# A change to a kernel

A Trainium2 kernel in Tile. Each change is traced through the code before it is run; then its result is given, and at the end why.

## The inputs

From the reference program:

~~~python
D_MODEL = 2048
BATCH = 1
SEQ = 512
DEPTH = 1
N_MEM = 256
EXPAND = 2
D_MIX = EXPAND * D_MODEL
N_GROUPS = 4
D_GROUP = D_MIX // N_GROUPS
CONV_WIDTH = 31
SHORT_CONV_WIDTH = 3
HYENA_ORDER = 2
HYENA_DIRS = 2
HYENA_BANDS = 16
HYENA_EMB = 1 + 2 * HYENA_BANDS
HYENA_FFN = 64
HYENA_FAST_DECAY = -math.log(1e-2) / 0.3
HYENA_SLOW_DECAY = -math.log(1e-2) / 1.5
MEM_HEADS = 4
MEM_HEAD_DIM = D_GROUP // MEM_HEADS
N_IN = 2 * D_GROUP + D_GROUP + (HYENA_ORDER + 1) * D_GROUP + D_GROUP + D_MIX
EPS = 1e-6
kernel_name = "hybrid_conv_fourier_hyena_memattn_encoder"
_drawn_inputs = setup_inputs
def setup_inputs(seed: int = 0) -> dict:
    key = jax.random.key(seed)
    ks = iter(jax.random.split(key, 40))
    f32 = jnp.float32
    def nrm(shape, scale):
        return scale * jax.random.normal(next(ks), shape, f32)
    def gain(shape):
        return 1.0 + nrm(shape, 0.05)
    G = D_GROUP
    decay_base = jnp.linspace(HYENA_SLOW_DECAY, HYENA_FAST_DECAY, G, dtype=f32)
    return {
        "x": nrm((BATCH, SEQ, D_MODEL), 1.0),
        "mem": nrm((BATCH, N_MEM, D_MODEL), 1.0),
        "positions": jnp.arange(SEQ, dtype=jnp.int32),
        "mem_norm_g": gain((D_MODEL,)),
        "pre_norm_g": gain((DEPTH, D_MODEL)),
        "post_norm_g": gain((DEPTH, D_MODEL)),
        "w_in": nrm((DEPTH, D_MODEL, N_IN), D_MODEL ** -0.5),
        "conv_dw_w": nrm((DEPTH, CONV_WIDTH, G), CONV_WIDTH ** -0.5),
        "conv_dw_b": nrm((DEPTH, G), 0.02),
        "conv_ln_g": gain((DEPTH, G)),
        "conv_ln_b": nrm((DEPTH, G), 0.02),
        "conv_pw_w": nrm((DEPTH, G, G), G ** -0.5),
        "conv_pw_b": nrm((DEPTH, G), 0.02),
        "fnet_w": nrm((DEPTH, G, G), G ** -0.5),
        "fnet_b": nrm((DEPTH, G), 0.02),
        "hy_short_w": nrm((DEPTH, SHORT_CONV_WIDTH, 3 * G), SHORT_CONV_WIDTH ** -0.5),
        "hy_short_b": nrm((DEPTH, 3 * G), 0.02),
        "hy_fw1": nrm((DEPTH, HYENA_EMB, HYENA_FFN), HYENA_EMB ** -0.5),
        "hy_fb1": nrm((DEPTH, HYENA_FFN), 0.1),
        "hy_freq1": gain((DEPTH, HYENA_FFN)),
        "hy_fw2": nrm((DEPTH, HYENA_FFN, HYENA_FFN), HYENA_FFN ** -0.5),
        "hy_fb2": nrm((DEPTH, HYENA_FFN), 0.1),
        "hy_freq2": gain((DEPTH, HYENA_FFN)),
        "hy_fw3": nrm((DEPTH, HYENA_FFN, HYENA_ORDER * HYENA_DIRS * G), HYENA_FFN ** -0.5),
        "hy_decay": decay_base * (1.0 + nrm((DEPTH, HYENA_ORDER, HYENA_DIRS, G), 0.1)),
        "hy_skip": nrm((DEPTH, HYENA_ORDER, G), 0.5),
        "mem_wk": nrm((DEPTH, D_MODEL, G), D_MODEL ** -0.5),
        "mem_wv": nrm((DEPTH, D_MODEL, G), D_MODEL ** -0.5),
        "group_norm_g": gain((DEPTH, D_MIX)),
        "w_out": nrm((DEPTH, D_MIX, D_MODEL), D_MIX ** -0.5),
    }
def setup_inputs(seed=0):
    import zlib
    import numpy as np
    out = dict(_drawn_inputs(seed))
    spreads = {}
    factors = {'conv_dw_b': 4.332,
     'conv_ln_g': 8.849,
     'conv_ln_b': 22.35,
     'conv_pw_b': 15.351,
     'fnet_b': 5.454,
     'hy_freq1': 3.427,
     'hy_freq2': 4.387,
     'hy_short_b': 3.517}
    for name, (base, spread) in spreads.items():
        noise = np.random.default_rng([zlib.crc32(name.encode()), seed]).standard_normal(out[name].shape)
        drawn = base * np.exp(spread * noise) if base else spread * noise
        out[name] = __import__('jax').numpy.asarray(drawn.astype(out[name].dtype))
    for name, factor in factors.items():
        out[name] = (out[name] * factor).astype(out[name].dtype)
    return out
~~~

## The kernel

This version passes the check below. Parts that the changes do not touch are left out, as marked.

~~~python
import math
from contextlib import ExitStack
import numpy as np
import concourse.bass as bass
import concourse.tile as tile
from concourse import mybir
from concourse.masks import make_identity
from concourse._compat import with_exitstack
F32 = mybir.dt.float32
F32R = mybir.dt.float32r
I32 = mybir.dt.int32
AF = mybir.ActivationFunctionType
ALU = mybir.AluOpType
AX = mybir.AxisListType
PSUM = bass.MemoryType.PSUM
DRAM = bass.MemoryType.DRAM
P = 128
L = 512
D = 2048
G = 1024
NM = 256
KD = D // P
CT = G // P
W31 = 31
PARS = (("small", 8), ("sh_b", 24), ("sh_w", 72), ("skip", 16), ("conv_b", 8), ("conv_w", 248), ("grp_g", 32), ("ln_g", 8), ("ln_b", 8), ("pw_b", 8), ("fn_b", 8))
NPAR = sum(n for _, n in PARS)
CONV1 = (0, 2, 4, 6)
EPS = 1e-6
MAGIC = 12582912.0
# ... lines 30 to 34 left out
def encoder_kernel(ctx: ExitStack, tc: tile.TileContext, a: dict, out: bass.AP):
    nc = tc.nc
    act, dve, pool, pe, sp = nc.scalar, nc.vector, nc.gpsimd, nc.tensor, nc.sync
    mul, add, sub = ALU.mult, ALU.add, ALU.subtract
    cst = ctx.enter_context(tc.tile_pool(name="cst", bufs=1))
    xgp = ctx.enter_context(tc.tile_pool(name="xgp", bufs=1))
    stg = ctx.enter_context(tc.tile_pool(name="stg", bufs=3))
    yp = ctx.enter_context(tc.tile_pool(name="yp", bufs=1))
    psf = ctx.enter_context(tc.tile_pool(name="psf", bufs=2, space=PSUM))
    psg = ctx.enter_context(tc.tile_pool(name="psg", bufs=6, space=PSUM))
    drm = ctx.enter_context(tc.tile_pool(name="drm", bufs=1, space=DRAM))
    kdm = drm.tile([P, CT, 256], F32, tag="kdm", name="kdm")
    vdm = drm.tile([P, 2, 1024], F32, tag="vdm", name="vdm")
    qdm = drm.tile([P, CT, 512], F32, tag="qdm", name="qdm")
    uid = [0]
    def nm(s):
        uid[0] += 1
        return f"{s}_{uid[0]}"
    def pf():
        return psf.tile([P, 512], F32, tag="pf", name=nm("pf"))
    def pg():
        return psg.tile([P, 512], F32, tag="pg", name=nm("pg"))
    def ytile(i, dt=F32):
        return yp.tile([P, 4, 512], dt, tag=f"y{i}", name=nm(f"y{i}"))
    def split(h, l, src, scale=None):
        if scale is None:
            act.activation(h, src, AF.Copy)
            dve.tensor_tensor(l, src, h, op=sub)
        else:
            act.activation(h, src, AF.Copy, scale=scale)
            dve.scalar_tensor_tensor(l, src, scale, h, op0=mul, op1=sub)
    def load(src, n=1024):
        raw = stg.tile([P, 1024], F32, tag="raw", name=nm("raw"))
        sp.dma_start(raw[:, :n], src)
        return raw
    def wsplit(src, n=512):
        h = stg.tile([P, 512], F32R, tag="wh", name=nm("wh"))
        l = stg.tile([P, 512], F32R, tag="wl", name=nm("wl"))
        split(h[:, :n], l[:, :n], src)
        return h, l
    def mm3(ps, wh, wl, xh, xl, start, stop):
        pe.matmul(ps, wh, xh, start=start, stop=False)
        pe.matmul(ps, wh, xl, start=False, stop=False)
        pe.matmul(ps, wl, xh, start=False, stop=stop)
    xts = [ytile(4 + i) for i in range(4)]
    norm_g = cst.tile([P, 2, KD], F32, tag="norm_g", name="norm_g")
    sp.dma_start(norm_g, a["norm_g"])
    mem_g, pre_g = norm_g[:, 0, :], norm_g[:, 1, :]
    par = cst.tile([P, NPAR], F32, tag="par", name="par")
    off = 0
    pv = {}
    for n_, w_ in PARS:
        pv[n_] = par[:, off:off + w_]
        off += w_
    conv_w = pv["conv_w"].rearrange("p (c t) -> p c t", c=CT)
    sh_w = pv["sh_w"].rearrange("p (c t) -> p c t", t=3)
    skip = pv["skip"].rearrange("p (o c) -> p o c", o=2)
    conv_b, ln_g, ln_b, pw_b, fn_b, sh_b, grp_g, small = (pv[n_] for n_ in ("conv_b", "ln_g", "ln_b", "pw_b", "fn_b", "sh_b", "grp_g", "small"))
    ident = cst.tile([P, P], F32, tag="ident", name="ident")
    make_identity(nc, ident)
    ones = cst.tile([P, P], F32, tag="ones", name="ones")
    dve.memset(ones, 1.0)
    epsc = cst.tile([P, 1], F32, tag="epsc", name="epsc")
    dve.memset(epsc, EPS)
    def rstd_of(pn, n, scale):
        r = cst.tile([P, 4], F32, tag="rstd", name=nm("rstd"), bufs=2)[:, 0:n]
        act.activation(r, pn, AF.Sqrt, bias=epsc, scale=scale)
        dve.reciprocal(r, r)
        return r
    def spread(dst, r, n, bank=None):
        pbc = (bank or pg)()
        for j in range(n):
            d = cst.tile([P, P], F32, tag="diag", name=nm("diag"), bufs=2)
# ... lines 108 to 110 left out
    def column_sums(pn, src, n, first, last):
        for j in range(n):
            pe.matmul(pn[:, j:j + 1], src[:, P * j:P * j + P], ones[:, 0:1], start=first and j == 0, stop=last and j == n - 1)
    hH = xgp.tile([P, KD, 512], F32R, tag="hH", name="hH")
    hL = xgp.tile([P, KD, 512], F32R, tag="hL", name="hL")
    h2s = cst.tile([P, 512], F32R, tag="rsg", name="h2s")
    w0 = ctx.enter_context(ExitStack())
    wp = w0.enter_context(tc.tile_pool(name="wx", bufs=2))
    def wt(tag, shape=(P, 512), dt=F32, bufs=2):
        return wp.tile(list(shape), dt, tag=tag, name=nm(tag), bufs=bufs)
# ... lines 121 to 124 left out
    cnt = [0]
    def mem_tile(k, stats):
        i = cnt[0] % 4
        cnt[0] += 1
        mt = ma[:, i // 2, 256 * (i % 2):256 * (i % 2) + 256]
        sp.dma_start(mt, a["memT"][:, k, :])
        mh, ml = mb[:, 2 * i, :], mb[:, 2 * i + 1, :]
        split(mh, ml, mt, mem_g[:, k:k + 1])
        if stats:
            if k == 0:
                act.activation(macc, mt, AF.Square)
            else:
                sq = wt("msq", (P, 256))
                act.activation(sq, mt, AF.Square)
                pool.tensor_tensor(macc, sq, macc, op=add)
        return mh, ml
    def mem_keys(k, mh, ml, raw):
        for hf in range(2):
            wh, wl = wsplit(raw[:, 512 * hf:512 * hf + 512])
            for m in range(4):
                s = slice(P * m, P * m + P)
                c = 4 * hf + m
                mm3(psk[c // 2][:, 256 * (c % 2):256 * (c % 2) + 256], wh[:, s], wl[:, s], mh, ml, k == 0 and c % 2 == 0, k == KD - 1 and c % 2 == 1)
    def mem_values(hf, mh, ml, raw, first, last):
        wh, wl = wsplit(raw)
        for m in range(2):
            s = slice(P * m, P * m + P)
            mm3(psv[hf][m], mh[:, s], ml[:, s], wh, wl, first, last)
    def mem_store(dst, ps, i):
        t = ma[:, 2 + i % 2, :]
        act.activation(t, ps, AF.Copy)
        sp.dma_start(dst, t)
# ... lines 157 to 177 left out
    negt = cst.tile([P, 4], F32, tag="negt", name="negt")
    def filter_net():
# ... lines 180 to 205 left out
        act.activation(h2t[64:], h2[64:], AF.Copy)
        dve.tensor_tensor(h2s[64:], h2[64:], h2t[64:], op=sub)
    psk = [pg() for _ in range(4)]
    psv = [[pg(), pg()], None]
    for k in range(8):
        mh, ml = mem_tile(k, True)
        raw = load(a["wk"][k])
        mem_keys(k, mh, ml, raw)
        raw = load(a["wv"][k][:, 0:512], 512)
        sp.dma_start(xts[k // 2][:, 2 * (k % 2):2 * (k % 2) + 2, :], a["xT"][:, 2 * k:2 * k + 2, :])
        mem_values(0, mh, ml, raw[:, 0:512], k == 0, False)
        if k == 1:
            filter_net()
        for i in range(2):
            x_ = xts[k // 2][:, 2 * (k % 2) + i, :]
            if k == 0 and i == 0:
                act.activation(xacc, x_, AF.Square)
            else:
                sq = wt("sq")
                act.activation(sq, x_, AF.Square)
                pool.tensor_tensor(xacc, sq, xacc, op=add)
    def project(b):
        ps = pf()
        for c in range(2):
            raw = load(a["w_std"][b, :, 1024 * c:1024 * c + 1024])
            for hf in range(2):
                wh, wl = wsplit(raw[:, 512 * hf:512 * hf + 512])
                for kk in range(4):
                    k = 8 * c + 4 * hf + kk
                    s = slice(P * kk, P * kk + P)
                    mm3(ps, wh[:, s], wl[:, s], hH[:, k, :], hL[:, k, :], k == 0, k == KD - 1)
        return ps
    cinv = cst.tile([P, 2, CT], F32, tag="cinv", name="cinv")
    kdr = [[drm.tile([P, 2, 4, 256], F32, tag=f"kd{cb}{o}", name=f"kd{cb}{o}") for o in range(2)] for cb in range(4)]
    pn = pf()
    column_sums(pn, xacc, 4, True, True)
    rs = wt("rs", bufs=1)
    spread(rs, rstd_of(pn[:, 0:4], 4, 1.0 / D), 4, pf)
    psv[1] = [pf(), pf()]
    for k in range(KD):
        hk = wt("hk")
        dve.scalar_tensor_tensor(hk, xts[k // 4][:, k % 4, :], pre_g[:, k:k + 1], rs, op0=mul, op1=mul)
        split(hH[:, k, :], hL[:, k, :], hk)
        if k % 2 == 0:
            kk = 8 + k // 2
            mh, ml = mem_tile(kk, True)
            raw = load(a["wk"][kk])
            mem_keys(kk, mh, ml, raw)
            raw = load(a["wv"][kk])
            for hf in range(2):
                mem_values(hf, mh, ml, raw[:, 512 * hf:512 * hf + 512], hf == 1 and kk == 8, hf == 0 and kk == KD - 1)
    for c in range(4):
        mem_store(kdm[:, 2 * c:2 * c + 2, :].rearrange("p a b -> p (a b)"), psk[c], c)
    for m in range(2):
        mem_store(vdm[:, m, 0:512], psv[0][m], m)
    rm = cst.tile([P, 2], F32, tag="rm", name="rm")
    pn = pg()
    column_sums(pn, macc, 2, True, True)
    dve.tensor_copy(rm, rstd_of(pn[:, 0:2], 2, 1.0 / D))
    for k in range(8):
        mh, ml = mem_tile(k, False)
        raw = load(a["wv"][k][:, 512:1024], 512)
        mem_values(1, mh, ml, raw[:, 0:512], False, k == 7)
    for m in range(2):
        mem_store(vdm[:, m, 512:1024], psv[1][m], m)
    w0.close()
    wv = ctx.enter_context(ExitStack())
    vxp = wv.enter_context(tc.tile_pool(name="vxp", bufs=1))
    w0 = ctx.enter_context(ExitStack())
    wp = w0.enter_context(tc.tile_pool(name="wp0", bufs=2))
    tabH = ytile(0, F32R).rearrange("p a b -> p (a b)")
    tabL = ytile(1, F32R).rearrange("p a b -> p (a b)")
    for i in range(2):
        raw = load(a["etab"][:, 1024 * i:1024 * i + 1024])
        for hf in range(2):
            s = slice(1024 * i + 512 * hf, 1024 * i + 512 * hf + 512)
            split(tabH[:, s], tabL[:, s], raw[:, 512 * hf:512 * hf + 512])
    n2 = cst.tile([P, 2, CT], F32, tag="n2", name="n2")
    pk = ytile(6)
    py = ytile(7)
    def filter_piece(cb, o, fh, fl, adec):
        abH = ytile(4 - 2 * o, F32R)
        abL = ytile(5 - 2 * o, F32R)
        acc = py[:, o, :]
        for jt in range(4):
            ps = pg()
            pe.matmul(ps, h2s[:, P * jt:P * jt + P], fh, start=True, stop=False)
            pe.matmul(ps, h2s[:, P * jt:P * jt + P], fl, start=False, stop=True)
            ex = wt("ex")
            act.activation(ex, adec, AF.Exp, scale=negt[:, jt:jt + 1])
            ft = wt("ft")
            dve.tensor_tensor(ft, ps, ex, op=mul)
            if jt == 0:
                dve.memset(ft[0:1, 256:512], 0.0)
            ab = wt("ab")
            dve.tensor_tensor(ab[:, :256], ft[:, :256], ft[:, 256:], op=add)
            dve.tensor_tensor(ab[:, 256:], ft[:, :256], ft[:, 256:], op=sub)
            if jt == 0:
                act.activation(acc, ft, AF.Square)
            else:
                sq = wt("fsq")
                act.activation(sq, ft, AF.Square)
                pool.tensor_tensor(acc, sq, acc, op=add)
            split(abH[:, jt, :], abL[:, jt, :], ab)
        for rt in range(2):
            pse, pso = pg(), pg()
            for par, pst in ((0, pse), (1, pso)):
                for cs in range(2):
                    for kt in range(2):
                        base = 1024 * cs + 512 * par + 256 * kt + P * rt
                        s = slice(base, base + P)
                        v = slice(256 * cs, 256 * cs + 256)
                        mm3(pst[:, v], tabH[:, s], tabL[:, s], abH[:, 2 * par + kt, v], abL[:, 2 * par + kt, v], kt == 0, kt == 1)
            sb = py[:, 2 + rt, :]
            act.activation(sb, pse, AF.Copy)
            kt_ = pk[:, 2 * rt:2 * rt + 2, :].rearrange("p a (c n) -> p (a c) n", c=2)
            sbv = sb.rearrange("p (c n) -> p c n", c=2)
            psv = pso.rearrange("p (c n) -> p c n", c=2)
            dve.tensor_tensor(kt_[:, 0::2, :], sbv, psv, op=add)
            dve.tensor_tensor(kt_[:, 1::2, :], sbv, psv, op=sub)
            sp.dma_start(kdr[cb][o][:, rt], kt_)
        pn = pg()
        for c in range(2):
            pe.matmul(pn[:, c:c + 1], acc[:, P * c:P * c + P], ones[:, 0:1], start=True, stop=False)
            pe.matmul(pn[:, c:c + 1], acc[:, 256 + P * c:256 + P * c + P], ones[:, 0:1], start=False, stop=True)
        dve.tensor_copy(n2[:, o, 2 * cb:2 * cb + 2], pn[:, 0:2])
    def query_early(i):
        ps = project(40 + i)
        t = cst.tile([P, 512], F32, tag="sgt", name=nm("sgt"))
        act.activation(t, ps, AF.Copy)
        sp.dma_start(qdm[:, i, :], t)
    for cb in range(4):
        for o in range(2):
            s = slice(512 * o, 512 * o + 512)
            rawf = wt("rawf")
            sp.dma_start(rawf[:64], a["fw3"][cb, :, s])
            sp.dma_start(rawf[64:], a["fw3"][cb, :, s])
            adec = wt("adec")
            sp.dma_start(adec, a["decay"][cb, s].partition_broadcast(P))
            dve.scalar_tensor_tensor(adec, adec, -1.0, adec, op0=mul, op1=ALU.max)
            fh = wt("fwH", dt=F32R)
            fl = wt("fwL", dt=F32R)
            split(fh, fl, rawf)
            filter_piece(cb, o, fh, fl, adec)
            if o == 1:
                query_early(cb)
    n2f = n2.rearrange("p a b -> p (a b)")
    cvf = cinv.rearrange("p a b -> p (a b)")
    act.activation(cvf, n2f, AF.Sqrt, bias=epsc)
    dve.reciprocal(cvf, cvf)
    dve.tensor_scalar(cvf, cvf, 1.0 / 1024.0, None, op0=mul)
    w0.close()
    def group_square(src, acc, sqt, first):
        if first:
            act.activation(acc, src, AF.Square)
        else:
            act.activation(sqt, src, AF.Square)
            pool.tensor_tensor(acc, sqt, acc, op=add)
    def channel_rstd(dst, acc):
        pn = pg()
        column_sums(pn, acc, 4, True, True)
        spread(dst, rstd_of(pn[:, 0:4], 4, 1.0 / G), 4)
    def sgtile():
        return cst.tile([P, 512], F32, tag="sgt", name=nm("sgt"))
    def group_norm(g, acc, tiles):
        r = cst.tile([P, 512], F32, tag="rsg", name=nm("rsg"))
        channel_rstd(r, acc)
        for ct in range(CT):
            y = tiles[ct // 4][:, ct % 4, :]
            dve.scalar_tensor_tensor(y, y, grp_g[:, CT * g + ct:CT * g + ct + 1], r, op0=mul, op1=mul)
    acch = [ytile(6), ytile(7)]
    csum = cst.tile([P, 512], F32, tag="gacc", name="csum", bufs=2)
    def conv_tile(ct, ub):
        pv = project(2 * ct)
        pg = project(2 * ct + 1)
        sg = sgtile()
        act.activation(sg, pg, AF.Sigmoid)
        u = ub[:, ct % 3, :]
        dve.tensor_tensor(u[:, 15:15 + L], pv, sg, op=mul)
        o = acch[ct // 4][:, ct % 4, :]
        act.activation(o, u[:, 0:L], AF.Identity, scale=conv_w[:, ct, 0:1], bias=conv_b[:, ct:ct + 1])
        for t in range(1, W31):
            dve.scalar_tensor_tensor(o, u[:, t:t + L], conv_w[:, ct, t:t + 1], o, op0=mul, op1=add)
        if ct == 1:
            pool.tensor_tensor(csum, o, acch[0][:, 0, :], op=add)
        elif ct > 1:
            pool.tensor_tensor(csum, o, csum, op=add)
    ub = yp.tile([P, 3, 544], F32, tag="y5", name="ubuf")
    dve.memset(ub, 0.0)
    mtab = yp.tile([P, 2, 2, 512], F32R, tag="y4", name="mtab")
    raw = load(a["mtab"])
    for i in range(2):
        split(mtab[:, 0, i, :], mtab[:, 1, i, :], raw[:, 512 * i:512 * i + 512])
    yC = [ytile(0), ytile(1)]
    kb = [ytile(2), ytile(3)]
    w1 = ctx.enter_context(ExitStack())
    wp = w1.enter_context(tc.tile_pool(name="wp1", bufs=2))
    def short(b, j):
        ps = project(b)
        t = vxp.tile([P, 512], F32, tag="vx", name=nm("vx"), bufs=5)
# ... lines 406 to 409 left out
    MH = [mtab[:, 0, i, :].rearrange("p (s r) -> p s r", s=2) for i in range(2)]
    ML = [mtab[:, 1, i, :].rearrange("p (s r) -> p s r", s=2) for i in range(2)]
    def long_conv(z, g, dst, o, ct):
        i = 2 * ct + o
        kt_ = kb[i % 3 // 2][:, 2 * (i % 3 % 2):2 * (i % 3 % 2) + 2, :].rearrange("p a b -> p (a b)").rearrange("p (r c n) -> p r c n", r=2, c=4)
        cs = slice(P * (ct % 2), P * (ct % 2) + P)
        for rt in range(2):
            sp.dma_start(kt_[:, rt], kdr[ct // 2][o][:, rt, :, cs])
        pq = wt("pq")
        dve.tensor_tensor(pq[:, 0:256], z[:, 0::2], z[:, 511::-2], op=add)
        dve.tensor_tensor(pq[:, 256:512], z[:, 0::2], z[:, 511::-2], op=sub)
        pt = pg()
        for st in range(2):
            for f in range(2):
                pe.transpose(pt[:, 256 * st + P * f:256 * st + P * f + P], pq[:, 256 * f + P * st:256 * f + P * st + P], ident)
        tH = wt("tH", dt=F32R)
        tL = wt("tL", dt=F32R)
        split(tH, tL, pt)
        tHv = tH.rearrange("p (s f n) -> p s f n", s=2, f=2)
        tLv = tL.rearrange("p (s f n) -> p s f n", s=2, f=2)
        pu, px = pg(), pg()
        for m, pst in ((0, pu), (1, px)):
            for rt in range(2):
                o_ = pst[:, 256 * rt:256 * rt + 256]
                for st in range(2):
                    s = slice(P * rt, P * rt + P)
                    if m == 0:
                        xh, xl = tHv[:, st], tLv[:, st]
                    else:
                        xh, xl = tHv[:, st, ::-1, :], tLv[:, st, ::-1, :]
                    mm3(o_, MH[m][:, st, s], ML[m][:, st, s], xh, xl, st == 0, st == 1)
        puv = pu.rearrange("p (r c n) -> p r c n", r=2, c=2)
        pxv = px.rearrange("p (r c n) -> p r c n", r=2, c=2)
        kc, ks = kt_[:, :, 0:2, :], kt_[:, :, 2:4, :]
        uH, uL, vH, vL = (wt(t, (P, 2, 2, P), F32R, 1) for t in ("uH", "uL", "vH", "vL"))
        for yh, yl, k1, k2, op in ((uH, uL, kc, ks, add), (vH, vL, ks, kc, sub)):
            p1 = wt("pp", (P, 2, 2, P), bufs=3)
            p2 = wt("pp", (P, 2, 2, P), bufs=3)
            dve.tensor_tensor(p1, puv, k1, op=mul)
            dve.tensor_tensor(p2, pxv, k2, op=mul)
            if op == add:
                dve.tensor_tensor(p1, p1, p2, op=add)
            else:
                dve.tensor_tensor(p1, p2, p1, op=sub)
            split(yh, yl, p1)
        pd = pg()
        for f in range(2):
            o_ = pd[:, 256 * f:256 * f + 256]
            n = 0
            for m, yh, yl, c in ((0, uH, uL, f), (1, vH, vL, 1 - f)):
                for rt in range(2):
                    mm3(o_, yh[:, rt, c, :], yl[:, rt, c, :], MH[m][:, rt, :], ML[m][:, rt, :], n == 0, n == 3)
                    n += 1
        ci = cinv[:, o, ct:ct + 1]
        dsb = wt("dsb", (P, 256))
        act.activation(dsb, pd[:, 256:512], AF.Copy, scale=ci)
        yc = wt("yc")
        dve.scalar_tensor_tensor(yc[:, 0::2], pd[:, 0:256], ci, dsb, op0=mul, op1=add)
        dve.scalar_tensor_tensor(yc[:, 511::-2], pd[:, 0:256], ci, dsb, op0=mul, op1=sub)
        dve.scalar_tensor_tensor(yc, z, skip[:, o, ct:ct + 1], yc, op0=mul, op1=add)
        dve.tensor_tensor(dst, yc, g, op=mul)
    gacc = cst.tile([P, 512], F32, tag="gacc", name="gaccC", bufs=2)
    for ct in range(CT):
        v = short(16 + 3 * ct, ct)
        x1 = short(16 + 3 * ct + 1, CT + ct)
        x2 = short(16 + 3 * ct + 2, 2 * CT + ct)
        z = kb[1][:, 2 + ct % 2, :]
        long_conv(v, x1, z, 0, ct)
        y = yC[ct // 4][:, ct % 4, :]
        long_conv(z, x2, y, 1, ct)
        group_square(y, gacc, wt("pp", (P, 2, 2, P), bufs=3).rearrange("p a b c -> p (a b c)"), ct == 0)
        if ct in CONV1:
            conv_tile(CONV1.index(ct), ub)
    for i in range(4, CT):
        query_early(i)
    group_norm(2, gacc, yC)
    w1.close()
    wv.close()
    def gate(g, ct, tiles):
        ps = project(48 + CT * g + ct)
        sg = sgtile()
        act.activation(sg, ps, AF.Silu)
        y = tiles[ct // 4][:, ct % 4, :]
        dve.tensor_tensor(y, y, sg, op=mul)
    w2 = ctx.enter_context(ExitStack())
    wp = w2.enter_context(tc.tile_pool(name="wp2", bufs=1))
# ... lines 496 to 500 left out
    w2i = ctx.enter_context(ExitStack())
    wp = w2i.enter_context(tc.tile_pool(name="wp2a", bufs=2))
    yB = [ytile(4), ytile(5)]
    acc5 = wt("acc5", (P, 258), bufs=1)
    psE = [pg() for _ in range(4)]
    psO = [pg() for _ in range(2)]
    for k in range(KD):
        raw = load(a["w_f"][k])
        h = wt("fh")
        pool.tensor_tensor(h, hH[:, k, :].bitcast(F32), hL[:, k, :].bitcast(F32), op=add)
        heo = wt("heo", (P, 514))
        dve.tensor_tensor(heo[:, 1:256], h[:, 1:256], h[:, 511:256:-1], op=add)
        dve.tensor_copy(heo[:, 0:257:256], h[:, 0:257:256])
        dve.memset(heo[:, 257:259], 0.0)
        dve.tensor_tensor(heo[:, 259:514], h[:, 1:256], h[:, 511:256:-1], op=sub)
        jh = wt("jh", (P, 514), F32R)
        jl = wt("jl", (P, 514), F32R)
        split(jh, jl, heo)
        if k == 0:
            dve.tensor_scalar(acc5, heo[:, 0:258], raw[:, 512:513], None, op0=mul)
        else:
            dve.scalar_tensor_tensor(acc5, heo[:, 0:258], raw[:, 512:513], acc5, op0=mul, op1=add)
        we = wt("we")
        pool.tensor_tensor(we, raw[:, 512:1024], raw[:, 0:512], op=add)
        act.activation(we[:, 0:1], raw[:, 0:1], AF.Copy)
        pool.tensor_tensor(raw[:, 0:512], raw[:, 0:512], raw[:, 512:1024], op=sub)
        weH, weL = wsplit(we)
        woH, woL = wsplit(raw[:, 0:512])
        for m in range(4):
            s = slice(P * m, P * m + P)
            mm3(psE[m][:, 0:258], weH[:, s], weL[:, s], jh[:, 0:258], jl[:, 0:258], k == 0, k == KD - 1)
        if k % 4 == 2:
            gate(2, k // 4, yC)
        for m in range(4):
            s = slice(P * m, P * m + P)
            mm3(psO[m // 2][:, 256 * (m % 2):256 * (m % 2) + 256], woH[:, s], woL[:, s], jh[:, 258:514], jl[:, 258:514], k == 0 and m % 2 == 0, k == KD - 1 and m % 2 == 1)
    p5 = pg()
    pe.matmul(p5[:, 0:258], ones, acc5, start=True, stop=True)
# ... lines 539 to 545 left out
    wp = w2i.enter_context(tc.tile_pool(name="wp2b", bufs=2))
# ... lines 547 to 550 left out
    NS = ((0, 128), (128, 256), (130, 258))
# ... lines 552 to 554 left out
        raw = load(a["cg"][c], 512)
# ... lines 556 to 569 left out
    for c in range(4):
        raw = load(a["sg"][c], 512)
        th, tl = wsplit(raw[:, 0:512])
        for n in range(2):
            s = slice(P * n, P * n + P)
            mm3(psS[n], ooH[:, c, s], ooL[:, c, s], th, tl, c == 0, c == 3)
    gate(2, 4, yC)
    gate(2, 5, yC)
    teH = wpo.tile([P, 3, 514], F32R, tag="eeH", name="teH")
    teL = wpo.tile([P, 3, 514], F32R, tag="eeL", name="teL")
    for n in range(3):
        split(teH[:, n, 0:512], teL[:, n, 0:512], psT[n])
        split(teH[:, n, 512:514], teL[:, n, 512:514], psX[:, 2 * n:2 * n + 2])
    toH = wpo.tile([P, 2, 512], F32R, tag="ooH", name="toH")
    toL = wpo.tile([P, 2, 512], F32R, tag="ooL", name="toL")
    for n in range(2):
        split(toH[:, n, :], toL[:, n, :], psS[n])
    conv_tile(4, ub)
    raw = load(a["cl"], 774)
    clH = wt("clH", (P, 3, 258), F32R, 1)
    clL = wt("clL", (P, 3, 258), F32R, 1)
    split(clH.rearrange("p a b -> p (a b)"), clL.rearrange("p a b -> p (a b)"), raw[:, 0:774])
    raw = load(a["sl"], 512)
    slH, slL = wsplit(raw[:, 0:512])
    fabH = wt("faH", (P, 5, 258), F32R, 1)
    fabL = wt("faL", (P, 5, 258), F32R, 1)
    fob = yp.tile([P, 2, 4, 256], F32R, tag="y2", name="fob")
    fobH, fobL = fob[:, 0], fob[:, 1]
    for k in range(5):
        ps = pg()
        s = slice(P * k, P * k + P) if k < 4 else slice(385, 513)
        for n in range(3):
            mm3(ps[:, 0:258], teH[:, n, s], teL[:, n, s], clH[:, n, :], clL[:, n, :], n == 0, n == 2)
        split(fabH[:, k, :], fabL[:, k, :], ps[:, 0:258])
        if k < 4:
            ps = pg()
            for n in range(2):
                v = slice(256 * n, 256 * n + 256)
                mm3(ps[:, 0:256], toH[:, n, s], toL[:, n, s], slH[:, v], slL[:, v], n == 0, n == 1)
            split(fobH[:, k, :], fobL[:, k, :], ps[:, 0:256])
    gate(2, 6, yC)
    gate(2, 7, yC)
    gacc = cst.tile([P, 512], F32, tag="gacc", name="gaccB", bufs=2)
    for hf in range(2):
        psE = [pg() for _ in range(4)]
        psO = [pg() for _ in range(2)]
        for k in range(4):
            raw = load(a["fw"][hf, k])
            we = wt("we", bufs=1)
            wo = wt("wo", bufs=1)
            pool.tensor_tensor(we, raw[:, 512:1024], raw[:, 0:512], op=add)
            pool.tensor_tensor(wo, raw[:, 0:512], raw[:, 512:1024], op=sub)
            if k == 0:
                act.activation(we[0:1, :], raw[0:1, 0:512], AF.Copy)
                rx = stg.tile([P, 1024], F32, tag="raw", name=nm("rx"))
                dve.memset(rx[:, 0:512], 0.0)
                sp.dma_start(rx[127:128, 0:512], a["fw"][hf, 0][0:1, 512:1024])
                xh, xl = wsplit(rx[:, 0:512])
                for m in range(4):
                    s = slice(P * m, P * m + P)
                    mm3(psE[m][:, 0:258], xh[:, s], xl[:, s], fabH[:, 4, :], fabL[:, 4, :], True, False)
            weH, weL = wsplit(we)
            woH, woL = wsplit(wo)
            for m in range(4):
                s = slice(P * m, P * m + P)
                mm3(psE[m][:, 0:258], weH[:, s], weL[:, s], fabH[:, k, :], fabL[:, k, :], False, k == 3)
                mm3(psO[m // 2][:, 256 * (m % 2):256 * (m % 2) + 256], woH[:, s], woL[:, s], fobH[:, k, :], fobL[:, k, :], k == 0 and m % 2 == 0, k == 3 and m % 2 == 1)
        for m in range(4):
            ct = 4 * hf + m
            bia = fn_b[:, ct:ct + 1]
            y = yB[hf][:, m, :]
            osb = wt("ob", (P, 256), bufs=1)
            act.activation(osb, psO[m // 2][:, 256 * (m % 2):256 * (m % 2) + 256], AF.Copy)
            dve.scalar_tensor_tensor(y[:, 0:256], psE[m][:, 0:256], bia, osb, op0=add, op1=sub)
            dve.scalar_tensor_tensor(y[:, 511:256:-1], psE[m][:, 1:256], bia, osb[:, 1:256], op0=add, op1=add)
            dve.tensor_scalar(y[:, 256:257], psE[m][:, 256:257], bia, None, op0=add)
            group_square(y, gacc, wt("we", bufs=1), ct == 0)
    group_norm(1, gacc, yB)
    w2i.close()
    w2.close()
    yM = [ytile(2), ytile(3)]
    w3 = ctx.enter_context(ExitStack())
    wp = w3.enter_context(tc.tile_pool(name="wp3", bufs=2))
    gacc = cst.tile([P, 512], F32, tag="gacc", name="gaccM", bufs=2)
    def query(hd):
        kf = wt("kf", (P, 2, 256), bufs=1)
        vf = wt("vf", (P, 2, 256), bufs=1)
        qf = wt("qf", (P, 2, 512), bufs=1)
        sp.dma_start(kf, kdm[:, 2 * hd:2 * hd + 2, :])
        sp.dma_start(vf, vdm[:, :, 256 * hd:256 * hd + 256])
        sp.dma_start(qf, qdm[:, 2 * hd:2 * hd + 2, :])
        kH = wt("kH", (P, 2, 256), F32R, 1)
        kL = wt("kL", (P, 2, 256), F32R, 1)
        vH = wt("vH", (P, 2, 256), F32R, 1)
        vL = wt("vL", (P, 2, 256), F32R, 1)
        qH = wt("qH", (P, 2, 512), F32R, 1)
        qL = wt("qL", (P, 2, 512), F32R, 1)
        for d in range(2):
            split(qH[:, d, :], qL[:, d, :], qf[:, d, :], 1.0 / 16.0)
        for d in range(2):
            dve.tensor_tensor(kf[:, d, :], kf[:, d, :], rsm, op=mul)
        split(kH, kL, kf)
        for m in range(2):
            split(vH[:, m, :], vL[:, m, :], vf[:, m, :], rm[:, m:m + 1])
        return kH, kL, vH, vL, qH, qL
    def attend(hd, kH, kL, vH, vL, qH, qL):
        pT = [pg(), pg()]
        for qt in range(4):
            ps = pg()
            for d in range(2):
                s = slice(P * qt, P * qt + P)
                mm3(ps[:, 0:256], qH[:, d, s], qL[:, d, s], kH[:, d, :], kL[:, d, :], d == 0, d == 1)
            st = wt("st", (P, 4), bufs=4)
            dve.tensor_reduce(st[:, 0:1], ps[:, 0:256], axis=AX.X, op=ALU.max, negate=True)
            pr = wt("pr", (P, 256), bufs=3)
            act.activation(pr, ps[:, 0:256], AF.Exp, bias=st[:, 0:1], accum_out=st[:, 1:2])
            dve.reciprocal(st[:, 2:3], st[:, 1:2])
            dve.tensor_scalar(pr, pr, st[:, 2:3], None, op0=mul)
            for m in range(2):
                pe.transpose(pT[m][:, P * qt:P * qt + P], pr[:, P * m:P * m + P], ident)
        po = [pg(), pg()]
        for m in range(2):
            tH = wt("aH", dt=F32R, bufs=1)
            tL = wt("aL", dt=F32R, bufs=1)
            split(tH, tL, pT[m])
            for d in range(2):
                s = slice(P * d, P * d + P)
                mm3(po[d], vH[:, m, s], vL[:, m, s], tH, tL, m == 0, m == 1)
        for d in range(2):
            ct = 2 * hd + d
            y = yM[ct // 4][:, ct % 4, :]
            act.activation(y, po[d], AF.Copy)
            group_square(y, gacc, wt("sq", bufs=1), ct == 0)
    rsm = wt("rsm", (P, 256), bufs=1)
    spread(rsm, rm, 2)
    ub2 = wt("ub2", (P, 3, 544), bufs=1)
    dve.memset(ub2, 0.0)
    for hd in range(4):
        attend(hd, *query(hd))
        if 5 + hd < CT:
            conv_tile(5 + hd, ub2)
        for i in range(2):
            gate(1, 2 * hd + i, yB)
    group_norm(3, gacc, yM)
    w3.close()
    w5 = ctx.enter_context(ExitStack())
    wp = w5.enter_context(tc.tile_pool(name="wp5", bufs=1))
    lnt = wt("lnt", (P, 4, 512), bufs=1)
    uH = wt("uH", (P, CT, 512), F32R, 1)
    uL = wt("uL", (P, CT, 512), F32R, 1)
    mean = lnt[:, 0, :]
    rstd = lnt[:, 1, :]
# ... lines 722 to 726 left out
    vacc = cst.tile([P, 512], F32, tag="gacc", name="vacc", bufs=2)
    for ct in range(CT):
# ... lines 729 to 734 left out
    for ct in range(CT):
# ... lines 736 to 742 left out
    gacc = cst.tile([P, 512], F32, tag="gacc", name="gaccA", bufs=2)
    for hf in range(2):
        accs = [pg() for _ in range(4)]
        for kp in range(4):
# ... lines 747 to 758 left out
    group_norm(0, gacc, yA)
    for ct in range(CT):
        gate(0, ct, yA)
    w5.close()
    ys = {0: yA, 1: yB, 2: yC, 3: yM}
    w4 = ctx.enter_context(ExitStack())
    wp = w4.enter_context(tc.tile_pool(name="wp4", bufs=3))
    ssq = cst.tile([P, 4, 4], F32, tag="ssq", name="ssq")
    xres = xgp.tile([P, 4, 4, 512], F32, tag="hH", name="xres")
    og = xgp.tile([P, 4, 4, 512], F32, tag="hL", name="og")
    for m in range(4):
        sp.dma_start(xres[:, m].rearrange("p a b -> p (a b)"), a["x"][P * m:P * m + P, :])
    order = [CT * g + ct for g in (2, 1, 3, 0) for ct in range(CT)]
    for r in range(4):
        accs = [pg() for _ in range(4)] if r % 2 == 0 else [pg(), pg(), pf(), pf()]
        gb = wt("gb", bufs=2)
        sp.dma_start(gb, a["post_g"][512 * r:512 * r + 512].partition_broadcast(P))
        for kp in range(16):
            raw = load(a["wo"][r, order[2 * kp] // 2])
            for kk in range(2):
                k = order[2 * kp + kk]
                wh, wl = wsplit(raw[:, 512 * kk:512 * kk + 512])
                jh = wt("jh", dt=F32R, bufs=3)
                jl = wt("jl", dt=F32R, bufs=3)
                split(jh, jl, ys[k // CT][k % CT // 4][:, k % 4, :])
                for m in range(4):
                    s = slice(P * m, P * m + P)
                    mm3(accs[m], jh[:, s], jl[:, s], wh, wl, kp + kk == 0, 2 * kp + kk == 31)
        for m in range(4):
            act.activation(og[:, m, r, :], accs[m], AF.Square, accum_out=ssq[:, m, r:r + 1])
            dve.tensor_tensor(og[:, m, r, :], accs[m], gb, op=mul)
        if r == 2:
            warm = cst.tile([P, 1], F32, tag="warm", name="warm")
            act.activation(warm, ssq[:, 0, 2:3], AF.Sqrt)
    for m in range(4):
        t = cst.tile([P, 1], F32, tag="st", name=nm("st"), bufs=2)
        dve.tensor_reduce(t, ssq[:, m, :], axis=AX.X, op=add)
        rst = rstd_of(t, 1, 1.0 / D)
        act.activation(og[:, m, 3, :], og[:, m, 3, :], AF.Copy, scale=rst)
        pool.tensor_tensor(xres[:, m, 3, :], xres[:, m, 3, :], og[:, m, 3, :], op=add)
        for r in range(3):
            dve.scalar_tensor_tensor(xres[:, m, r, :], og[:, m, r, :], rst, xres[:, m, r, :], op0=mul, op1=add)
        for hf in range(2):
            sp.dma_start(out[P * m:P * m + P, 1024 * hf:1024 * hf + 1024], xres[:, m, 2 * hf:2 * hf + 2, :].rearrange("p a b -> p (a b)"))
    w4.close()
def _tables():
    i = np.arange(256)
    th = np.pi * np.outer(4 * i + 1, 4 * i + 1) / 2048.0
    m = np.stack([np.cos(th) + np.sin(th), np.cos(th) - np.sin(th)])
    t = {"mtab": m.reshape(2, 2, P, 256).transpose(2, 0, 1, 3).reshape(P, 1024)}
    phi = np.pi * (4 * i + 1) / 1024.0
    e = np.stack([f(np.outer(2 * i + par, phi)) for f in (np.cos, np.sin) for par in (0, 1)])
    t["etab"] = e.reshape(4, 2, P, 256).transpose(2, 0, 1, 3).reshape(P, 2048)
    c = np.arange(512)
    ang = 2.0 * np.pi * (np.outer(c, c) % 1024) / 1024.0
    alt = np.tile((-1.0) ** c / P, (P, 1))
    t["cg"] = np.concatenate([np.cos(ang).reshape(4, P, 512), alt[None]])
    t["sg"] = np.sin(ang).reshape(4, P, 512)
    cgx = np.zeros((P, 5, 2))
    cgx[:, :4, 0] = ((-1.0) ** np.arange(P))[:, None]
    cgx[:, 4, 0] = 1.0 / P
    t["cgx"] = cgx.reshape(P, 10)
    sc = 1.0 / math.sqrt(L * G)
    cl = np.zeros((3 * P, 258))
    n, l = np.arange(257), np.arange(257)
    cos = sc * np.cos(2.0 * np.pi * (np.outer(n, l) % 512) / 512.0)
    cl[:256, :257] = cos[:256]
    cl[2 * P + 126, :257] = cos[256]
    t["cl"] = cl.reshape(3, P, 258).transpose(1, 0, 2).reshape(P, 774)
    n = np.arange(256)
    sl = sc * np.sin(2.0 * np.pi * (np.outer(n, n) % 512) / 512.0)
    t["sl"] = sl.reshape(2, P, 256).transpose(1, 0, 2).reshape(P, 512)
    band = np.zeros((33, 3))
    b = np.linspace(1e-4, 15.0, 16)
    band[:16, 0] = b
    band[16:32, 0] = b
    band[:16, 1] = 0.25
    band[:16, 2] = 0.5 * np.pi
    t["band"] = band
    return {k: np.ascontiguousarray(v.astype(np.float32)) for k, v in t.items()}
def _arrange(inp):
    v = {k: np.asarray(x) for k, x in inp.items()}
    def cm(x, n=None):
        return x.reshape(-1, P).T
# ... lines 843 to 850 left out
    for ct in range(CT):
        cols += [P * ct, G + P * ct]
    for ct in range(CT):
# ... lines 854 to 879 left out
    par["small"] = sm
    r["par"] = np.concatenate([par[k].reshape(P, w) for k, w in PARS], axis=1)
    fwp = np.zeros((P, 2, P), np.float32)
    fwp[:32, 0, :64] = v["hy_fw1"][0][1:]
    fwp[32, 0, :64] = v["hy_fw1"][0][0]
    fwp[:64, 1, :64] = fwp[:64, 1, 64:] = v["hy_fw2"][0]
    r["fwp"] = fwp
    r["fw3"] = v["hy_fw3"][0].reshape(64, 2, 2, 4, 256).transpose(3, 0, 1, 2, 4).reshape(4, 64, 1024)
    r["decay"] = v["hy_decay"][0].reshape(2, 2, 4, 256).transpose(2, 0, 1, 3).reshape(4, 1024)
    pos = v["positions"].reshape(2, P, 2)
    r["pos"] = np.concatenate([np.tile(pos.transpose(2, 0, 1).reshape(1, L), (P, 1)), pos.transpose(1, 2, 0).reshape(P, 4)], axis=1)
    r["wk"] = v["mem_wk"][0].reshape(KD, P, G)
    r["wv"] = v["mem_wv"][0].reshape(KD, P, G)
    r["wo"] = v["w_out"][0].reshape(16, 2, P, 4, 512).transpose(3, 0, 2, 1, 4).reshape(4, 16, P, 1024)
    r.update(t)
    return {k: np.ascontiguousarray(x) for k, x in r.items()}
def _program(arrays):
    import concourse.bacc as bacc
    nc = bacc.Bacc("TRN2", target_bir_lowering=False, num_devices=1)
    aps = {k: nc.dram_tensor(f"in_{k}_dram", x.shape, mybir.dt.from_np(x.dtype), kind="ExternalInput").ap() for k, x in arrays.items()}
    out = nc.dram_tensor("out_0_dram", (L, D), F32, kind="ExternalOutput").ap()
# ... lines 901 to 903 left out
def kernel(**inputs):
    from concourse.bass_utils import run_bass_kernel_spmd
    arrays = _arrange(inputs)
    nc = _program(arrays)
    r = run_bass_kernel_spmd(nc, [{f"in_{k}_dram": x for k, x in arrays.items()}], core_ids=[0])
    return r.results[0]["out_0_dram"].reshape(1, L, D)
~~~

## The check

Each version is built for the chip and then run in the instruction-level simulator with its race detector on. The run must end, and the outputs must be finite and agree with the reference within bounds. A version can fail by a data race, a semaphore race, a deadlock, NaN or inf, wrong values, a read of memory that it has not written, or a refusal by the build. The simulator fills memory that was never written with NaN and refuses most reads of bytes that still belong to an earlier tile. Tile gives a tile its slot at its first write; tiles of one tag take their slots in the order in which the code first writes them, while other ready work may be reordered; a deadlock over slots is found when the kernel is built. The race detector takes semaphore waits and drains, with what follows from them, as order. Queue order serves between TensorE's matmuls and transposes, except in the row-tile case below; on another engine it does not order a compute instruction's write after an earlier compute instruction's read, whatever the distance. It also counts as data races, when nothing orders them, two engines on one PSUM bank and 32-partition quadrant, reads included; two matmuls from different row tiles of one tiling mode into one bank and quadrant; and two Pool instructions in which different Q7 cores both read or both write the same 16 partitions, the cores being counted from each operand's start partition. A wait on an engine's compute instruction covers its earlier compute instructions. Most reads of SBUF or PSUM bytes last written under another tensor's name are refused, padding included.

## Change 1, to the kernel above

~~~diff
--- before.py
+++ after.py
@@ -46,6 +46,7 @@
     kdm = drm.tile([P, CT, 256], F32, tag="kdm", name="kdm")
     vdm = drm.tile([P, 2, 1024], F32, tag="vdm", name="vdm")
     qdm = drm.tile([P, CT, 512], F32, tag="qdm", name="qdm")
+    ddr = drm.tile([4, 1024], F32, tag="ddr", name="ddr")
     uid = [0]
     def nm(s):
         uid[0] += 1
@@ -96,6 +97,8 @@
     dve.memset(ones, 1.0)
     epsc = cst.tile([P, 1], F32, tag="epsc", name="epsc")
     dve.memset(epsc, EPS)
+    warm = cst.tile([P, 1], F32, tag="warm", name="warm")
+    act.activation(warm, epsc, AF.Square)
     def rstd_of(pn, n, scale):
         r = cst.tile([P, 4], F32, tag="rstd", name=nm("rstd"), bufs=2)[:, 0:n]
         act.activation(r, pn, AF.Sqrt, bias=epsc, scale=scale)
@@ -209,7 +212,11 @@
     psv = [[pg(), pg()], None]
     for k in range(8):
         mh, ml = mem_tile(k, True)
-        raw = load(a["wk"][k])
+        if k == 0:
+            raw = load(a["wk"][k][:, 0:512], 512)
+            sp.dma_start(raw[:, 512:1024], a["wk"][k][:, 512:1024])
+        else:
+            raw = load(a["wk"][k])
         mem_keys(k, mh, ml, raw)
         raw = load(a["wv"][k][:, 0:512], 512)
         sp.dma_start(xts[k // 2][:, 2 * (k % 2):2 * (k % 2) + 2, :], a["xT"][:, 2 * k:2 * k + 2, :])
@@ -237,6 +244,17 @@
         return ps
     cinv = cst.tile([P, 2, CT], F32, tag="cinv", name="cinv")
     kdr = [[drm.tile([P, 2, 4, 256], F32, tag=f"kd{cb}{o}", name=f"kd{cb}{o}") for o in range(2)] for cb in range(4)]
+    tabH = ytile(0, F32R).rearrange("p a b -> p (a b)")
+    tabL = ytile(1, F32R).rearrange("p a b -> p (a b)")
+    for i in range(2):
+        raw = load(a["etab"][:, 1024 * i:1024 * i + 1024])
+        for hf in range(2):
+            s = slice(1024 * i + 512 * hf, 1024 * i + 512 * hf + 512)
+            split(tabH[:, s], tabL[:, s], raw[:, 512 * hf:512 * hf + 512])
+    dec = wt("dec", (P, 32), bufs=1)
+    sp.dma_start(dec, a["decay"])
+    dve.scalar_tensor_tensor(dec, dec, -1.0, dec, op0=mul, op1=ALU.max)
+    sp.dma_start(ddr.rearrange("a (b n) -> (a b) n", n=32), dec)
     pn = pf()
     column_sums(pn, xacc, 4, True, True)
     rs = wt("rs", bufs=1)
@@ -262,24 +280,18 @@
     pn = pg()
     column_sums(pn, macc, 2, True, True)
     dve.tensor_copy(rm, rstd_of(pn[:, 0:2], 2, 1.0 / D))
-    for k in range(8):
-        mh, ml = mem_tile(k, False)
-        raw = load(a["wv"][k][:, 512:1024], 512)
-        mem_values(1, mh, ml, raw[:, 0:512], False, k == 7)
-    for m in range(2):
-        mem_store(vdm[:, m, 512:1024], psv[1][m], m)
     w0.close()
     wv = ctx.enter_context(ExitStack())
     vxp = wv.enter_context(tc.tile_pool(name="vxp", bufs=1))
     w0 = ctx.enter_context(ExitStack())
     wp = w0.enter_context(tc.tile_pool(name="wp0", bufs=2))
-    tabH = ytile(0, F32R).rearrange("p a b -> p (a b)")
-    tabL = ytile(1, F32R).rearrange("p a b -> p (a b)")
-    for i in range(2):
-        raw = load(a["etab"][:, 1024 * i:1024 * i + 1024])
-        for hf in range(2):
-            s = slice(1024 * i + 512 * hf, 1024 * i + 512 * hf + 512)
-            split(tabH[:, s], tabL[:, s], raw[:, 512 * hf:512 * hf + 512])
+    def late_values():
+        for k in range(8):
+            mh, ml = mem_tile(k, False)
+            raw = load(a["wv"][k][:, 512:1024], 512)
+            mem_values(1, mh, ml, raw[:, 0:512], False, k == 7)
+        for m in range(2):
+            mem_store(vdm[:, m, 512:1024], psv[1][m], m)
     n2 = cst.tile([P, 2, CT], F32, tag="n2", name="n2")
     pk = ytile(6)
     py = ytile(7)
@@ -296,7 +308,7 @@
             ft = wt("ft")
             dve.tensor_tensor(ft, ps, ex, op=mul)
             if jt == 0:
-                dve.memset(ft[0:1, 256:512], 0.0)
+                pool.memset(ft[0:1, 256:512], 0.0)
             ab = wt("ab")
             dve.tensor_tensor(ab[:, :256], ft[:, :256], ft[:, 256:], op=add)
             dve.tensor_tensor(ab[:, 256:], ft[:, :256], ft[:, 256:], op=sub)
@@ -341,14 +353,15 @@
             sp.dma_start(rawf[:64], a["fw3"][cb, :, s])
             sp.dma_start(rawf[64:], a["fw3"][cb, :, s])
             adec = wt("adec")
-            sp.dma_start(adec, a["decay"][cb, s].partition_broadcast(P))
-            dve.scalar_tensor_tensor(adec, adec, -1.0, adec, op0=mul, op1=ALU.max)
+            sp.dma_start(adec, ddr[cb, s].partition_broadcast(P))
             fh = wt("fwH", dt=F32R)
             fl = wt("fwL", dt=F32R)
             split(fh, fl, rawf)
             filter_piece(cb, o, fh, fl, adec)
-            if o == 1:
-                query_early(cb)
+            if cb + o == 0:
+                late_values()
+            elif cb < 2 or o == 1 and cb == 2:
+                query_early(2 * cb + o - 1)
     n2f = n2.rearrange("p a b -> p (a b)")
     cvf = cinv.rearrange("p a b -> p (a b)")
     act.activation(cvf, n2f, AF.Sqrt, bias=epsc)
@@ -375,13 +388,15 @@
             dve.scalar_tensor_tensor(y, y, grp_g[:, CT * g + ct:CT * g + ct + 1], r, op0=mul, op1=mul)
     acch = [ytile(6), ytile(7)]
     csum = cst.tile([P, 512], F32, tag="gacc", name="csum", bufs=2)
-    def conv_tile(ct, ub):
+    def conv_proj(ct, ub):
         pv = project(2 * ct)
         pg = project(2 * ct + 1)
         sg = sgtile()
         act.activation(sg, pg, AF.Sigmoid)
         u = ub[:, ct % 3, :]
         dve.tensor_tensor(u[:, 15:15 + L], pv, sg, op=mul)
+    def conv_taps(ct, ub):
+        u = ub[:, ct % 3, :]
         o = acch[ct // 4][:, ct % 4, :]
         act.activation(o, u[:, 0:L], AF.Identity, scale=conv_w[:, ct, 0:1], bias=conv_b[:, ct:ct + 1])
         for t in range(1, W31):
@@ -479,7 +494,8 @@
         long_conv(z, x2, y, 1, ct)
         group_square(y, gacc, wt("pp", (P, 2, 2, P), bufs=3).rearrange("p a b c -> p (a b c)"), ct == 0)
         if ct in CONV1:
-            conv_tile(CONV1.index(ct), ub)
+            conv_proj(CONV1.index(ct), ub)
+            conv_taps(CONV1.index(ct), ub)
     for i in range(4, CT):
         query_early(i)
     group_norm(2, gacc, yC)
@@ -501,13 +517,15 @@
     w2i = ctx.enter_context(ExitStack())
     wp = w2i.enter_context(tc.tile_pool(name="wp2a", bufs=2))
     yB = [ytile(4), ytile(5)]
+    ubm = yp.tile([P, 3, 544], F32, tag="y3", name="ubm")
+    dve.memset(ubm, 0.0)
     acc5 = wt("acc5", (P, 258), bufs=1)
     psE = [pg() for _ in range(4)]
     psO = [pg() for _ in range(2)]
     for k in range(KD):
         raw = load(a["w_f"][k])
         h = wt("fh")
-        pool.tensor_tensor(h, hH[:, k, :].bitcast(F32), hL[:, k, :].bitcast(F32), op=add)
+        dve.tensor_tensor(h, hH[:, k, :].bitcast(F32), hL[:, k, :].bitcast(F32), op=add)
         heo = wt("heo", (P, 514))
         dve.tensor_tensor(heo[:, 1:256], h[:, 1:256], h[:, 511:256:-1], op=add)
         dve.tensor_copy(heo[:, 0:257:256], h[:, 0:257:256])
@@ -521,9 +539,9 @@
         else:
             dve.scalar_tensor_tensor(acc5, heo[:, 0:258], raw[:, 512:513], acc5, op0=mul, op1=add)
         we = wt("we")
-        pool.tensor_tensor(we, raw[:, 512:1024], raw[:, 0:512], op=add)
+        dve.tensor_tensor(we, raw[:, 512:1024], raw[:, 0:512], op=add)
         act.activation(we[:, 0:1], raw[:, 0:1], AF.Copy)
-        pool.tensor_tensor(raw[:, 0:512], raw[:, 0:512], raw[:, 512:1024], op=sub)
+        dve.tensor_tensor(raw[:, 0:512], raw[:, 0:512], raw[:, 512:1024], op=sub)
         weH, weL = wsplit(we)
         woH, woL = wsplit(raw[:, 0:512])
         for m in range(4):
@@ -584,7 +602,7 @@
     toL = wpo.tile([P, 2, 512], F32R, tag="ooL", name="toL")
     for n in range(2):
         split(toH[:, n, :], toL[:, n, :], psS[n])
-    conv_tile(4, ub)
+    conv_proj(4, ubm)
     raw = load(a["cl"], 774)
     clH = wt("clH", (P, 3, 258), F32R, 1)
     clL = wt("clL", (P, 3, 258), F32R, 1)
@@ -617,8 +635,8 @@
             raw = load(a["fw"][hf, k])
             we = wt("we", bufs=1)
             wo = wt("wo", bufs=1)
-            pool.tensor_tensor(we, raw[:, 512:1024], raw[:, 0:512], op=add)
-            pool.tensor_tensor(wo, raw[:, 0:512], raw[:, 512:1024], op=sub)
+            dve.tensor_tensor(we, raw[:, 512:1024], raw[:, 0:512], op=add)
+            dve.tensor_tensor(wo, raw[:, 0:512], raw[:, 512:1024], op=sub)
             if k == 0:
                 act.activation(we[0:1, :], raw[0:1, 0:512], AF.Copy)
                 rx = stg.tile([P, 1024], F32, tag="raw", name=nm("rx"))
@@ -645,6 +663,7 @@
             dve.tensor_scalar(y[:, 256:257], psE[m][:, 256:257], bia, None, op0=add)
             group_square(y, gacc, wt("we", bufs=1), ct == 0)
     group_norm(1, gacc, yB)
+    conv_taps(4, ubm)
     w2i.close()
     w2.close()
     yM = [ytile(2), ytile(3)]
@@ -707,7 +726,8 @@
     for hd in range(4):
         attend(hd, *query(hd))
         if 5 + hd < CT:
-            conv_tile(5 + hd, ub2)
+            conv_proj(5 + hd, ub2)
+            conv_taps(5 + hd, ub2)
         for i in range(2):
             gate(1, 2 * hd + i, yB)
     group_norm(3, gacc, yM)
@@ -769,28 +789,7 @@
     for m in range(4):
         sp.dma_start(xres[:, m].rearrange("p a b -> p (a b)"), a["x"][P * m:P * m + P, :])
     order = [CT * g + ct for g in (2, 1, 3, 0) for ct in range(CT)]
-    for r in range(4):
-        accs = [pg() for _ in range(4)] if r % 2 == 0 else [pg(), pg(), pf(), pf()]
-        gb = wt("gb", bufs=2)
-        sp.dma_start(gb, a["post_g"][512 * r:512 * r + 512].partition_broadcast(P))
-        for kp in range(16):
-            raw = load(a["wo"][r, order[2 * kp] // 2])
-            for kk in range(2):
-                k = order[2 * kp + kk]
-                wh, wl = wsplit(raw[:, 512 * kk:512 * kk + 512])
-                jh = wt("jh", dt=F32R, bufs=3)
-                jl = wt("jl", dt=F32R, bufs=3)
-                split(jh, jl, ys[k // CT][k % CT // 4][:, k % 4, :])
-                for m in range(4):
-                    s = slice(P * m, P * m + P)
-                    mm3(accs[m], jh[:, s], jl[:, s], wh, wl, kp + kk == 0, 2 * kp + kk == 31)
-        for m in range(4):
-            act.activation(og[:, m, r, :], accs[m], AF.Square, accum_out=ssq[:, m, r:r + 1])
-            dve.tensor_tensor(og[:, m, r, :], accs[m], gb, op=mul)
-        if r == 2:
-            warm = cst.tile([P, 1], F32, tag="warm", name="warm")
-            act.activation(warm, ssq[:, 0, 2:3], AF.Sqrt)
-    for m in range(4):
+    def finish(m):
         t = cst.tile([P, 1], F32, tag="st", name=nm("st"), bufs=2)
         dve.tensor_reduce(t, ssq[:, m, :], axis=AX.X, op=add)
         rst = rstd_of(t, 1, 1.0 / D)
@@ -798,9 +797,36 @@
         pool.tensor_tensor(xres[:, m, 3, :], xres[:, m, 3, :], og[:, m, 3, :], op=add)
         for r in range(3):
             dve.scalar_tensor_tensor(xres[:, m, r, :], og[:, m, r, :], rst, xres[:, m, r, :], op0=mul, op1=add)
-        for hf in range(2):
-            sp.dma_start(out[P * m:P * m + P, 1024 * hf:1024 * hf + 1024], xres[:, m, 2 * hf:2 * hf + 2, :].rearrange("p a b -> p (a b)"))
-    w4.close()
+            if r == 1:
+                sp.dma_start(out[P * m:P * m + P, 0:1024], xres[:, m, 0:2, :].rearrange("p a b -> p (a b)"))
+        for r in (2, 3):
+            sp.dma_start(out[P * m:P * m + P, 512 * r:512 * r + 512], xres[:, m, r, :])
+    rounds = [(0, (0, 1, 2, 3)), (1, (0, 1, 2, 3)), (2, (0, 1, 2, 3)), (3, (0, 1)), (3, (2, 3))]
+    for r, ms in rounds:
+        accs = {m: (pg if r % 2 == 0 or m < 2 else pf)() for m in ms}
+        gb = wt("gb", bufs=2)
+        sp.dma_start(gb, a["post_g"][512 * r:512 * r + 512].partition_broadcast(P))
+        c0, c1 = P * ms[0], P * ms[-1] + P
+        for kp in range(16):
+            if ms[0] == 2 and kp in (3, 6):
+                finish(kp // 3 - 1)
+            raw = load(a["wo"][r, order[2 * kp] // 2])
+            for kk in range(2):
+                k = order[2 * kp + kk]
+                wh, wl = wsplit(raw[:, 512 * kk:512 * kk + 512])
+                jh = wt("jh", dt=F32R, bufs=3)
+                jl = wt("jl", dt=F32R, bufs=3)
+                split(jh[:, c0:c1], jl[:, c0:c1], ys[k // CT][k % CT // 4][:, k % 4, c0:c1])
+                for m in ms:
+                    s = slice(P * m, P * m + P)
+                    mm3(accs[m], jh[:, s], jl[:, s], wh, wl, kp + kk == 0, 2 * kp + kk == 31)
+        for m in ms:
+            act.activation(og[:, m, r, :], accs[m], AF.Square, accum_out=ssq[:, m, r:r + 1])
+            dve.tensor_tensor(og[:, m, r, :], accs[m], gb, op=mul)
+        if r == 2:
+            act.activation(warm, ssq[:, 0, 2:3], AF.Sqrt)
+    finish(2)
+    finish(3)
 def _tables():
     i = np.arange(256)
     th = np.pi * np.outer(4 * i + 1, 4 * i + 1) / 2048.0
@@ -885,7 +911,7 @@
     fwp[:64, 1, :64] = fwp[:64, 1, 64:] = v["hy_fw2"][0]
     r["fwp"] = fwp
     r["fw3"] = v["hy_fw3"][0].reshape(64, 2, 2, 4, 256).transpose(3, 0, 1, 2, 4).reshape(4, 64, 1024)
-    r["decay"] = v["hy_decay"][0].reshape(2, 2, 4, 256).transpose(2, 0, 1, 3).reshape(4, 1024)
+    r["decay"] = v["hy_decay"][0].reshape(2, 2, 4, 256).transpose(2, 0, 1, 3).reshape(P, 32)
     pos = v["positions"].reshape(2, P, 2)
     r["pos"] = np.concatenate([np.tile(pos.transpose(2, 0, 1).reshape(1, L), (P, 1)), pos.transpose(1, 2, 0).reshape(P, 4)], axis=1)
     r["wk"] = v["mem_wk"][0].reshape(KD, P, G)
~~~

### Trace

1. Hunks in order.
- New DRAM tile `ddr` [4, 1024].
- `warm` allocated early, written by ScalarE Square of `epsc`.
- `wk[0]` loaded as two DMAs into one `raw`.
- `tabH`/`tabL` (tags y0, y1) moved earlier; new `dec` [128, 32], stored to `ddr`.
- The last `mem_tile` loop moves into `late_values`, after `w0.close()`.
- `ft` memset goes to Pool.
- `adec` read from `ddr`; `late_values` and `query_early` calls rescheduled.
- `conv_tile` split into `conv_proj` and `conv_taps`.
- New `ubm` on tag y3; several adds move from Pool to VectorE.
- Tile 4: projection into `ubm`, taps after `group_norm(1, ...)`.
- Output rounds: r = 3 split by m, `finish(m)`, three stores per m, `w4.close()` dropped.
- `decay` reshaped to (128, 32).

2. `late_values`, PSUM. `psv[1] = [pf(), pf()]` holds both slots of psf until `mem_store(vdm[:, m, 512:1024], psv[1][m], m)`. Does anything ask for pf in between? `filter_piece` uses only `pg()`. Its line `psv = pso.rearrange(...)` is local, since the function assigns the name, so the outer list is intact. `late_values` runs at cb = 0, o = 0, and the first `project` comes at cb = 0, o = 1, after the stores. The group began at `hf == 1 and kk == 8` and stops at `k == 7`; the matmuls between go to psg banks, so the written-bits of the two psf banks stay set.

3. `late_values`, SBUF. `mem_tile` writes `mt = ma[...]` by DMA and `mh, ml = mb[...]` by `split`; `mem_store` writes `ma[:, 2 + i % 2, :]`. With stats False neither `macc` nor `wt("msq")` is touched. The lines that allocate `ma` and `mb` (121 to 124) are left out. Printed shapes: `ma` is indexed [:, 0..3, 0..511], the shape of a `ytile`; `mb` has 8 rows of 256. Two cases follow.
- Case a: they come from pool "wx". Then `late_values` uses tiles of a pool closed by `w0.close()`.
- Case b: they sit on y tags. y4 to y7 are held by `xts` during the first loop, so only y0 to y3 are free. This needs the next two steps.

4. Tags y0 and y1. `tabH` is now first written before the second k loop, which calls `mem_tile(kk, True)`. It is read in `filter_piece(0, 0)`, before `late_values`, and in all seven later pieces. If `ma` or `mb` were on y0 or y1 (bufs = 1), `tabH` would wait for the release of that tile, which needs `late_values`, whose matmuls are independent of `tabH`, so the scheduler could still place them first. The `split` of etab would, however, hold a `raw` slot: two etab `raw` tiles of three stay unread, one slot still rotates in write order only if slots are taken from the free pool. The printed lines do not fix the tag, so nothing is concluded here.

5. Tags y2 and y3. `abH = ytile(4 - 2 * o)`, `abL = ytile(5 - 2 * o)`: o = 0 takes y4, y5 (last read of `xts` in the second k loop, done); o = 1 takes y2, y3. `late_values` is placed after piece (0, 0) and before piece (0, 1), exactly the last point at which y2 and y3 are not yet claimed. With `ma`, `mb` on y2, y3, their last accesses are the stores in `late_values`, and `abH` of o = 1 is first written afterwards; no cycle forms. This placement is consistent with case b but does not prove it; case a stays open.

6. `query_early` indices. (0,1): 0; (1,0): 1; (1,1): 2; (2,0): `cb < 2` false, `o == 1` false, none; (2,1): 2·2 + 1 − 1 = 4; cb = 3: none. The early calls therefore cover 0, 1, 2, 4. The later loop is unchanged: `for i in range(4, CT): query_early(i)` covers 4, 5, 6, 7. Before the change `query_early(cb)` covered 0, 1, 2, 3. Index 3 is now never called, and index 4 is called twice with the same values.

7. Who writes `qdm[:, 3, :]`? The only printed writer is `sp.dma_start(qdm[:, i, :], t)` in `query_early`. The reader is `sp.dma_start(qf, qdm[:, 2 * hd:2 * hd + 2, :])`; hd = 0 reads rows 0, 1, both written; hd = 1 reads rows 2, 3. Row 3 of this DRAM tile was never written, on any schedule. The DMA reads unwritten memory. If the read is let through, it carries NaN: `split(qH[:, 1, :], ...)`, the scores of head 1, `yM` tiles 2 and 3, `gacc`, the group norm, and every output row. Whether the simulator refuses a DMA read of fresh DRAM or passes the NaN on, the Trainium skill does not say; the check lists a read of unwritten memory as a failure of its own, and that read precedes any NaN in a computed value.

8. `dec` and `ddr`. The flat order of decay is cb·1024 + j; row p of (128, 32) starts at 32p, and `"a (b n) -> (a b) n"` with b = 32 puts row a·32 + b at a·1024 + 32b. The orders agree. max(−x, x) is applied once instead of eight times. The store to `ddr` and the reads name one tile, so Tile adds the wait. `dec` costs 128 bytes per partition.

9. Small items. The two `wk[0]` DMAs write columns 0:512 and 512:1024 of one tile, both before `mem_keys`. The Pool memset has an SBUF operand on partition 0, one core, and is ordered by tile dependence against the VectorE write of `ft`. The VectorE adds have SBUF inputs starting at partition 0. `warm` is written twice on ScalarE under one name.

10. `ubm` on y3. The previous y3 tile is `kb[1]`, last read in `long_conv`. `fob` uses y2. The memset covers all 3 × 544 columns; `conv_proj(4)` writes row 1, columns 15:527; `conv_taps(4)` reads up to column 541, inside 544. `yM[1]` (y3) is first written at hd = 2, after the taps. `ub` is 6528 bytes, under the 8192 of the tag. `csum` and the `gacc` tiles share two slots: `gaccB` is released in `group_norm(1)`, and `gaccM` takes that slot.

11. Output rounds. (3, (0, 1)) uses pg with c0:c1 = 0:256; (3, (2, 3)) uses pf with 256:512, and the slices `s` read only those columns of `jh`. `finish(0)` at kp = 3 and `finish(1)` at kp = 6 read `ssq[:, m, 0:4]`, complete after the fourth round. Stores cover columns 0:1024, 1024:1536, 1536:2048. The dropped `w4.close()` is covered by `ctx.enter_context(ExitStack())`.

12. Weighing. The certain fault is the read of `qdm[:, 3, :]` at hd = 1, which no line writes. A fault from `ma`/`mb` (step 3, case a) would come earlier but rests on unseen lines. The forecast is a read of unwritten memory, with NaN as the close alternative report.

Verdict before the run: it reads memory that it has not written, or goes out of bounds (chance of passing: 3 in 100).

### Result

The version produced NaN or inf.

~~~text
NonfiniteError: qdm_77 has 65536 nan elements, 50%
~~~

## Trying a fix

Steps 6 and 7 found it: qdm_77 is that DRAM tile, and the 65536 NaN are 128 x 512, row 3, half of the two rows loaded for hd = 1. The repair caps the early index at 3, since the later loop already writes row 4.

~~~diff
--- before.py
+++ after.py
@@ -362,5 +362,5 @@
                 late_values()
             elif cb < 2 or o == 1 and cb == 2:
-                query_early(2 * cb + o - 1)
+                query_early(min(2 * cb + o - 1, 3))
     n2f = n2.rearrange("p a b -> p (a b)")
     cvf = cinv.rearrange("p a b -> p (a b)")
~~~

The early calls become 0, 1, 2, 3 and the later loop adds 4 to 7, so each of the eight rows of `qdm` is written once. The number and places of the calls stay, hence slots of `raw`, `pf` and `sgt` are used as in the version that built. What remains is a second fault after head 1, in the late taps or the output rounds; their indices and columns recount correctly. Chance of passing: 91 in 100.

The patched version passed the check.

The patched version passed, which confirms that the unwritten row was the fault and that no second one trips the check; it was not run on a chip. The patch cures the fault, adds no order and gives up only the duplicate early write of row 4. Another place to mend is the later loop: `range(3, CT)`, with the early call at (2,1) dropped; no run tested that. The try puts the late taps after head 1, but in the code `conv_taps(4, ubm)` stands before the loop over the heads.

## Why change 1 failed

The deciding rule comes from the code: every row that `query` reads needs a writer. Tile can order a read after a write, but it supplies no write that the code leaves out. Before the change `if o == 1: query_early(cb)` used the loop variable itself as the index, so the early rows ended exactly where `range(4, CT)` begins.

A chip would be harmed too (not run): half of the query channels of head 1 would be whatever those DRAM bytes held.

The trace in hindsight. Step 6 decided it by enumerating the indices; step 7 followed the missing row to its reader. Steps 6 and 7 hold. Step 12 and the verdict named the right fault but put the wrong report first: they forecast a read of unwritten memory, and the run reported NaN, which step 12 kept only as the alternative. Step 5 has a slip that does not touch the result: `mem_store` uses only `ma`, so the last access of `mb` is the matmuls of `mem_values`, not the stores.

The result settles the doubt of step 7: the unwritten row is reported as NaN, in `qdm` itself.

Steps 3 to 5 rested on the left-out allocation of `ma` and `mb`, and step 4 guessed at scheduling without concluding. The patched version keeps `late_values` after `w0.close()` and the early `tabH`/`tabL`, so the possible second fault of step 3 does not trip the check; the chip is not run.

To carry over. When calls that fill a tile, in DRAM or on the chip, are rescheduled under a new condition and index formula, list every index produced across all call sites and compare the set with the rows the consumer reads. Where each row was written once before, a duplicated index with an unchanged call count means that one is missing.
